# A change to a kernel

A Trainium2 kernel in raw Bass. Each change is traced through the code before it is run; then its result is given, and at the end why.

## The inputs

From the reference program:

~~~python
D_MODEL = 2048
BATCH = 1
SEQ = 256
DEPTH = 1
PLE_DIM = 256
D_FF = 5632
EPS = 1e-6
MLA_HEADS = 8
QK_NOPE = 128
QK_ROPE = 64
QK_HEAD = QK_NOPE + QK_ROPE
V_HEAD = 128
Q_LORA = 512
KV_LORA = 256
ROPE_BASE = 10000.0
Q_BLOCK = 128
MLA_OUT = MLA_HEADS * V_HEAD
MLA_IN = Q_LORA + KV_LORA + QK_ROPE
RWKV_HEAD = 64
RWKV_HEADS = 16
RWKV_DIM = RWKV_HEADS * RWKV_HEAD
DECAY_LORA = 64
AAA_LORA = 64
GATE_LORA = 128
GN_EPS = 64e-5
RWKV_IN = 3 * RWKV_DIM + DECAY_LORA + AAA_LORA + GATE_LORA
D_MIX = MLA_OUT + RWKV_DIM
D_IN = MLA_IN + RWKV_IN
kernel_name = "hymba_mla_rwkv7_macaron_ple"
~~~

The reference program's inputs, by name, type and shape:

~~~text
x: float32 [1, 256, 2048]
p: float32 [1, 1, 256, 256]
norm_ffn1: float32 [1, 2048]
w1_gate: float32 [1, 2048, 5632]
w1_up: float32 [1, 2048, 5632]
w1_down: float32 [1, 5632, 2048]
norm_mix: float32 [1, 2048]
w_in: float32 [1, 2048, 4160]
q_a_norm: float32 [1, 512]
w_q_b: float32 [1, 512, 1536]
kv_a_norm: float32 [1, 256]
w_kv_b: float32 [1, 256, 2048]
q_norm: float32 [1, 192]
k_norm: float32 [1, 192]
mu_shift: float32 [1, 3328]
w0: float32 [1, 1024]
w_w2: float32 [1, 64, 1024]
a0: float32 [1, 1024]
w_a2: float32 [1, 64, 1024]
w_g2: float32 [1, 128, 1024]
k_k: float32 [1, 1024]
k_a: float32 [1, 1024]
r_k: float32 [1, 16, 64]
ln_x_w: float32 [1, 1024]
ln_x_b: float32 [1, 1024]
w_out: float32 [1, 2048, 2048]
norm_ffn2: float32 [1, 2048]
w2_gate: float32 [1, 2048, 5632]
w2_up: float32 [1, 2048, 5632]
w2_down: float32 [1, 5632, 2048]
norm_ple: float32 [1, 2048]
w_ple_gate: float32 [1, 2048, 2048]
w_ple_proj: float32 [1, 256, 2048]
~~~

## The kernel

This version passes the check below. Parts that the changes do not touch are left out, as marked.

~~~python
from collections import namedtuple
from contextlib import ExitStack
import numpy as np
import concourse.bass as bass
from concourse import mybir
F32 = mybir.dt.float32
F32R = mybir.dt.float32r
U32 = mybir.dt.uint32
ALU = mybir.AluOpType
ACT = mybir.ActivationFunctionType
X_AXIS = mybir.AxisListType.X
P = 128
SEQ, D, FF, PLE = 256, 2048, 5632, 256
# ... lines 14 to 27 left out
NCHUNK = SEQ // CHUNK
COLS = 512
BLK = 2048
NFF = FF // COLS
FKT = COLS // P
RAW, WHI, WLO = 3, 3, 2
FFN_BLOCKS = 12 * NFF
FFN1 = 0
WIN = FFN1 + FFN_BLOCKS
WIN_CHUNKS = [(0, Q_LORA), (Q_LORA, KV_LORA + ROPE), (MLA_IN + 3 * RD, LORA)] + \
             [(MLA_IN + COLS * j, COLS) for j in (0, 2, 4, 1, 3, 5)]
NEARLY = 3
QB = WIN + 4 * NEARLY
KVB = QB + HEADS * QK // COLS
WIN2 = KVB + 2
LATE = 4 * (len(WIN_CHUNKS) - NEARLY)
WOUT = WIN2 + LATE
PROJ = WOUT + 16
FFN2 = PROJ + 2
GATE = FFN2 + FFN_BLOCKS
# ... lines 48 to 53 stand in the diff
    return BLK
LEVELS = (1, 2, 4, 8, 16, 32)
Front = namedtuple("Front", "aa sigw pin pinv pex kk bb k2 tmn")
def constant_table():
    s, t = np.arange(P)[:, None], np.arange(P)[None, :]
    same = (s // CHUNK) == (t // CHUNK)
    cs, ct = s % CHUNK, np.arange(CHUNK)[None, :]
    rate = -np.exp(-0.5)
    parts = {
        "ident": s == t,
        "cum_in": rate / 2 * (same & (s <= t)),
        "cum_ex": rate / 2 * (same & (s < t)),
        "cum_all": rate / 2 * ((s // CHUNK) == np.arange(2)[None, :]),
        "from_in": rate / 2 * (cs + 1.0),
        "half_from_inv": -rate / 2 * (cs + 1.0) - np.log(2.0),
        "from_ex": rate / 2 * cs,
        "from_all": np.full((P, 1), rate / 2 * CHUNK),
        "mask_b": np.concatenate([-1.0 * (cs < ct), cs <= ct], 1),
        "mask_k": np.concatenate([cs < ct, cs <= ct], 1),
# ... lines 73 to 90 left out
def hybrid_layer(nc, table, w, out):
    where = constant_table()[1]
    ctx = ExitStack()
    with ctx:
        base = [nc.sbuf_base + (-nc.sbuf_base) % 64]
# ... lines 96 to 101 left out
        def sb(name, shape, dt=F32, at=None):
            if at is None:
                at = base[0]
                base[0] += -(-size(shape) // 64) * 64
                assert base[0] <= limit, (name, base[0] - limit)
            return nc.alloc_sbuf_tensor_at(name, shape, dt, offset=at)
        RAW0 = base[0]
        raw = sb("raw", [P, RAW, BLK])
        WHI0 = base[0]
        whi = sb("whi", [P, WHI, BLK], F32R)
        wlo = sb("wlo", [P, WLO, BLK], F32R)
# ... lines 113 to 115 left out
        HT = base[0]
        hT_hi = sb("hT_hi", [P, FKT, SEQ], F32R)
        hT_lo = sb("hT_lo", [P, FKT, SEQ], F32R)
        con = sb("con", [P, table.shape[1]])
        gains = sb("gains", [P, 70])
        sums = sb("sums", [P, 16])
        rstd = sb("rstd", [P, 16])
        zeros = sb("zeros", [P, RWKV_IN // P])
        gate_step = sb("gate_step", [P, 3])
        R0 = base[0]
        def const(name):
            a, n = where[name]
            return con[:, a:a + n]
        def phase():
            base[0] = R0
        silu_g = sb("silu_g", [P, TT, COLS])
        h = sb("h", [P, TT, COLS])
        scratch = sb("scratch", [P, D])
        gain_rows = sb("gain_rows", [70, P])
        p_in = sb("p_in", [P, TT, PLE])
        proj = sb("proj", [P, TT, D])
# ... lines 137 to 142 stand in the diff
        kv = sb("kv", [P, TT, HEADS * (NOPE + VH)])
        ZM0 = base[0]
        zm = sb("zm", [P, TT, MLA_IN])
        sc0 = sb("sc0", [P, 4, P], at=ZM0)
        sc1 = sb("sc1", [P, 4, SEQ], at=ZM0 + 2048)
        krg = sb("krg", [P, TT, ROPE])
        gqk = sb("gqk", [P, 2, QK])
        ssq = sb("ssq", [P, 3, TT, HEADS])
        mx = sb("mx", [P, 2, 4])
        den = sb("den", [P, 2, 4])
        KR0 = base[0]
        kr = sb("kr", [P, TT, HEADS, ROPE])
        zl = sb("zl", [P, TT, LORA], at=KR0)
        pl = sb("pl", [P, TT, LORA], at=KR0 + 2048)
        T0 = base[0]
        qT = sb("qT", [P, 4, SEQ])
        kT = sb("kT", [P, 4, SEQ])
        qrT = sb("qrT", [P, 4, SEQ])
        krT = sb("krT", [P, 4, SEQ])
# ... lines 162 to 165 left out
        sq = sb("sq", [P, HEADS, QK], at=base[0])
        mla_end = base[0]
# ... lines 168 to 184 left out
        AB0 = base[0]
# ... lines 186 to 190 left out
        S = sb("S", [P, 2, RN])
        SP = sb("SP", [P, 2, RN])
# ... lines 193 to 200 left out
        assert base[0] >= mla_end
# ... lines 202 to 204 left out
        MU0 = base[0]
# ... lines 206 to 210 left out
        base[0] = WHI0
        zz_b = sb("zz_b", [P, TT, 3, 256])
        gc_b = sb("gc_b", [P, 3, 256])
        wl3_b = sb("wl3_b", [P, 3, 256])
        gg_third = sb("gg_third", [P, TT, 256])
        assert base[0] + 9 * 2048 <= WHI0 + 4 * BLK * (WHI + WLO)
        later_front = front_buffers(base[0], "")
        def out_gate(r):
            return (gg[:, 0, :, :], gg[:, 1, :, :], gg_third[:, :, :])[r % 3]
        def fr(r):
            return later_front if r else first_front
        ZZ, GC, WL = (zz_a, zz_b), (gc_a, gc_b), (wl3_a, wl3_b)
        z_dram = nc.dram_tensor("z_scratch", [SEQ + 1, RWKV_IN], F32, kind="Internal").ap()
        PS = ctx.enter_context(nc.psum_tensor("PS", [P, 8, COLS], F32))
        ident = const("ident")
        def sem(name):
            return ctx.enter_context(nc.semaphore(name))
        gain_loaded, ident_loaded, gains_loaded, con_loaded = map(
            sem, ("gain_loaded", "ident_loaded", "gains_loaded", "con_loaded"))
        x_loaded = [sem(f"x_loaded{q}") for q in range(4)]
# ... lines 231 to 236 stand in the diff
        qk_var, qk_rstd = sem("qk_var"), sem("qk_rstd")
        silu_ready, h_ready, h_turned, hT_hi_ready, hT_ready = map(
            sem, ("silu_ready", "h_ready", "h_turned", "hT_hi_ready", "hT_ready"))
        vec, pool_chain, zero_row = sem("vec"), sem("pool_chain"), sem("zero_row")
        z_evac, lora_stored, zero_stored = sem("z_evac"), sem("lora_stored"), sem("zero_stored")
        z_stored, z_shifted = sem("z_stored"), sem("z_shifted")
        lora_loaded, gqk_loaded = sem("lora_loaded"), sem("gqk_loaded")
        lora_mixed, lora_curved, lora_turned, lora_ready = map(sem, ("lora_mixed", "lora_curved", "lora_turned", "lora_ready"))
        lat_squares, lat_turned, lat_hi, lat_ready = map(sem, ("lat_squares", "lat_turned", "lat_hi", "lat_ready"))
        q_evac, kv_evac, q_squares, k_squares = map(sem, ("q_evac", "kv_evac", "q_squares", "k_squares"))
        q_roped, k_gained, k_scaled, qk_turned, qT_ready, kT_ready = map(
            sem, ("q_roped", "k_gained", "k_scaled", "qk_turned", "qT_ready", "kT_ready"))
        scored, neg_max, exps, probs_ready, probs_turned = map(
            sem, ("scored", "neg_max", "exps", "probs_ready", "probs_turned"))
        PT_ready, attended, ho_ready, head_hi, heads_out = map(sem, ("PT_ready", "attended", "ho_ready", "head_hi", "heads_out"))
        group_loaded = [sem(f"group_loaded{k}") for k in range(2)]
        first_loaded = sem("first_loaded")
        norm_loaded, lora_out, gates_ready, exps_ready = map(sem, ("norm_loaded", "lora_out", "gates_ready", "exps_ready"))
        kk_var, kk_pow, out_var, out_pow = map(sem, ("kk_var", "kk_pow", "out_var", "out_pow"))
        norm_used, front_ready, v_handed, turned, AR_a, AR_v = map(
            sem, ("norm_used", "front_ready", "v_handed", "turned", "AR_a", "AR_v"))
        bonus_ready, decayed, out_centred = map(sem, ("bonus_ready", "decayed", "out_centred"))
        kk_scaled, kk_squared, out_squared = map(sem, ("kk_scaled", "kk_squared", "out_squared"))
        ab_done, ak_done, ab_ready, ak_ready = map(sem, ("ab_done", "ak_done", "ab_ready", "ak_ready"))
        xinit, inv_q, inv_qs, inv_x = map(sem, ("xinit", "inv_q", "inv_qs", "inv_x"))
        low_ready, up_ready = sem("low_ready"), sem("up_ready")
        y_done, y_ready, w1_done, w1_ready, w2_done, w2_ready = map(
            sem, ("y_done", "y_ready", "w1_done", "w1_ready", "w2_done", "w2_ready"))
        ws_done, u_ready, rs_done, rs_copied, ds_done, s_ready, ou_done, ou_read = map(
            sem, ("ws_done", "u_ready", "rs_done", "rs_copied", "ds_done", "s_ready", "ou_done", "ou_read"))
        o_ready, o_turned = sem("o_ready"), sem("o_turned")
        proj_evac, p_loaded, p_turned, p_hi, p_ready, gate_ready, y_added, stored, first_tile_done = map(
            sem, ("proj_evac", "p_loaded", "p_turned", "p_hi", "p_ready", "gate_ready", "y_added", "stored", "first_tile_done"))
        block = ctx.enter_context(nc.Block())
# ... lines 271 to 280 stand in the diff
            if n >= BLOCKS:
                return
            wd = block_width(n)
            act.wait_ge(raw_loaded[n % RAW], 16 * (n // RAW + 1) + 64 * it)
# ... lines 285 to 292 stand in the diff
            if n >= WLO:
                dve.wait_ge(block_used, n - WLO + 1 + 12 * it)
# ... lines 295 to 301 stand in the diff
                    for g in range(len(banks)):
                        acc = PS[:, banks[g][t], 0:cols]
                        c = slice(j * wd + g * cols, j * wd + (g + 1) * cols)
# ... lines 305 to 311 stand in the diff
            return 4 + u if k == 2 and u < 2 else 2 + (u % 6 if k == 0 else u % 2)
        def turn_x(pe, k, units):
            for u in units:
                if k == 0 and u % 2 == 0:
                    pe.wait_ge(x_loaded[u // 2], 16)
                if k and u % 2 == 0:
                    pe.wait_ge(banks_read, (READ_FFN1 + 4 * NFF, READ_FFN2, READ_FFN2 + 4 * NFF)[k - 1] - 3 + u // 2)
                if u >= {0: 6, 2: 4}.get(k, 2):
                    pe.wait_ge(xT_ready, 8 * k + u - (1 if k else 5))
                for j in range(2):
                    for t in range(TT):
                        ins = nc.tensor.transpose(PS[:, turn_bank(k, u), j * SEQ + t * P:j * SEQ + (t + 1) * P],
                                                  x[:, t, (2 * u + j) * P:(2 * u + j + 1) * P], ident)
                ins.then_inc(xT_turned, 1)
        def xT_parts_hi(act, k, units):
            for u in units:
                act.wait_ge(xT_turned, 8 * k + u + 1)
                for j in range(2):
                    kt = 2 * u + j
                    ins = nc.scalar.activation(xT_hi[:, kt, :], PS[:, turn_bank(k, u), j * SEQ:(j + 1) * SEQ], ACT.Copy,
                                               scale=gains[:, 16 * k + kt:16 * k + kt + 1])
# ... lines 333 to 347 left out
        def h_turn(pe, f, i, it=0, b=6):
# ... lines 349 to 356 left out
        def down(pe, f, n, i, it=0, last=False, turn_next=False):
# ... lines 358 to 368 left out
        def first_products(pe):
            for j in range(FKT):
                pe.wait_ge(first_lo_ready if j < FKT // 2 else lo_ready, 1)
                for t in range(TT):
                    acc, c = PS[:, t, :], slice(j * COLS, (j + 1) * COLS)
                    a, b = xT_hi[:, j, t * P:(t + 1) * P], xT_lo[:, j, t * P:(t + 1) * P]
                    nc.tensor.matmul(acc, a, whi[:, 0, c], start=j == 0, stop=False)
                    nc.tensor.matmul(acc, a, wlo[:, 0, c], start=False, stop=False)
                    ins = nc.tensor.matmul(acc, b, whi[:, 0, c], start=False, stop=False)
            ins.then_inc(block_used, 1)
        def pe_columns(pe, f, n, i, it=0, turn_next=False):
# ... lines 380 to 386 left out
        def pe_ffn(pe, f, B):
            turn_x(pe, 2 * f, range(2 * f, 4))
            for s in range(4):
# ... lines 390 to 392 left out
                else:
                    products(pe, B + s, xT_hi, xT_lo, range(4 * s, 4 * s + 4), [(0, 1)], COLS, s == 0, s == 3)
# ... lines 395 to 401 left out
            for s in range(4):
                products(pe, B + 4 + s, xT_hi, xT_lo, range(4 * s, 4 * s + 4), [(2, 3)], COLS, s == 0, s == 3)
            with pe.Fori(0, NFF - 2) as it:
                pe_columns(pe, f, B + 8, 0, it)
            pe_columns(pe, f, B + FFN_BLOCKS - 16, NFF - 2, turn_next=True)
            down(pe, f, B + FFN_BLOCKS - 4, NFF - 1, last=True)
        def silu(act, f, B, it=0):
            act.wait_ge(block_used, B + 4 + 12 * it)
            for t in range(TT):
                ins = nc.scalar.activation(silu_g[:, t, :], PS[:, t, :], ACT.Silu, scale=rstd[:, 4 * f + t:4 * f + t + 1])
            ins.then_inc(silu_ready, 1)
        def hT_part_hi(act, f, i, it=0, dst=None, b=6):
            act.wait_ge(h_turned, NFF * f + i + 1 + it)
            nc.scalar.activation((dst or hT_hi)[:, :, :].rearrange("p (b j) s -> p b (j s)", b=2), PS[:, b:b + 2, :],
                                 ACT.Copy).then_inc(hT_hi_ready, 1)
        def act_start(act):
            nc.scalar.activation(gate_step[:, 2:3], gains[:, 0:1], ACT.Copy).then_inc(table_loaded, 1)
            xT_parts_hi(act, 0, (0, 1))
            act.wait_ge(raw_loaded[0], 16)
            for c, done in ((slice(0, BLK // 2), first_hi_ready), (slice(BLK // 2, BLK), hi_ready)):
                nc.scalar.activation(whi[:, 0, c], raw[:, 0, c], ACT.Copy).then_inc(done, 1)
# ... lines 423 to 425 left out
        def act_ffn(act, f, B):
# ... lines 427 to 430 left out
            for s in range(8):
                if f or s >= 2:
                    split_hi(act, B + s + 2)
# ... lines 434 to 437 left out
                if s == 4:
                    act.wait_ge(rstd_ready, 4 * f + 1)
                    silu(act, f, B)
            with act.Fori(0, NFF - 2) as it:
                for s in range(12):
                    split_hi(act, B + 8 + s + 2, it)
                    if s == 4:
                        hT_part_hi(act, f, 0, it)
                        silu(act, f, B + 8, it)
            n = B + FFN_BLOCKS - 16
# ... lines 448 to 454 left out
            for s in range(4):
                split_hi(act, B + FFN_BLOCKS - 4 + s + 2)
            xT_parts_hi(act, 2 * f + 1, range(4))
        def hidden(dve, f, n, i, it=0):
            dve.wait_ge(silu_ready, NFF * f + i + 1 + it)
            dve.wait_ge(block_used, n + 12 * it)
# ... lines 461 to 464 left out
        def hT_part_lo(dve, f, i, it=0, dst=None, hi=None, b=6):
# ... lines 466 to 469 left out
        def update_x(dve, n, j, factor, it=0):
            dve.wait_ge(block_used, n + 1 + 12 * it)
            b = 4 + 2 * (j % 2)
            for t in range(TT):
                ins = nc.vector.scalar_tensor_tensor(x[:, t, j * COLS:(j + 1) * COLS], PS[:, b + t, :], factor,
                                                     x[:, t, j * COLS:(j + 1) * COLS], ALU.mult, ALU.add)
            ins.then_inc(banks_read, 1)
        def dve_start(dve):
            xT_parts_lo(dve, 0, (0, 1))
            for c, begun, done in ((slice(0, BLK // 2), first_hi_ready, first_lo_ready), (slice(BLK // 2, BLK), hi_ready, lo_ready)):
                dve.wait_ge(begun, 1)
                nc.vector.tensor_tensor(wlo[:, 0, c], raw[:, 0, c], f32(whi[:, 0, c]), ALU.subtract).then_inc(done, 1)
# ... lines 482 to 484 left out
        def dve_columns(dve, f, n, i, it=0):
# ... lines 486 to 494 left out
        def dve_ffn(dve, f, B):
# ... lines 496 to 499 left out
            for s in range(8):
                if f or s >= 3:
                    split_lo(dve, B + s + 1)
# ... lines 503 to 510 left out
            split_lo(dve, B + 9)
            hidden(dve, f, B + 8, 0)
            with dve.Fori(0, NFF - 2) as it:
                dve_columns(dve, f, B + 8, 0, it)
                update_x(dve, B + 19, 3, 0.5, it)
                split_lo(dve, B + 8 + 12 + 1, it)
            n = B + FFN_BLOCKS - 16
# ... lines 518 to 521 left out
            for s in range(4):
                if s:
                    split_lo(dve, B + FFN_BLOCKS - 4 + s + 1)
                    update_x(dve, B + FFN_BLOCKS - 4 + s - 1, s - 1, 0.5)
            xT_parts_lo(dve, 2 * f + 1, (0, 1))
            update_x(dve, B + FFN_BLOCKS - 1, 3, 0.5)
# ... lines 528 to 612 left out
        def z_out(act, ci):
            act.wait_ge(block_used, win_block(ci) + 4)
# ... lines 615 to 617 left out
            for t in range(TT):
                dst = zm[:, t, 0:cols] if ci == 0 else zm[:, t, Q_LORA:MLA_IN] if ci == 1 else zl[:, t, :] if ci == 2 \
                    else zst[:, t, :]
                ins = nc.scalar.activation(dst, PS[:, z_banks(ci)[t], 0:cols], ACT.Copy, scale=rstd[:, 2 + t:3 + t])
            ins.then_inc(z_evac, 1)
        def act_w_in(act):
            xT_parts_hi(act, 1, (4, 5))
            def lat_hi_parts(kts):
                for kt in kts:
                    dst = hT_hi[:, kt, :] if kt < 4 else kvT_hi[:, kt - 4, :]
                    ins = nc.scalar.activation(dst, PS[:, kt // 2, (kt % 2) * SEQ:(kt % 2 + 1) * SEQ], ACT.Copy,
                                               scale=gains[:, 64 + kt:65 + kt])
# ... lines 630 to 655 left out
            for j in range(3):
                act.wait_ge(block_used, QB + j + 1)
                for t in range(TT):
                    ins = nc.scalar.activation(q[:, t, j * COLS:(j + 1) * COLS], PS[:, CHUNK_BANKS[(NEARLY + j) % 2][t], :],
                                               ACT.Copy, scale=rstd[:, 8 + t:9 + t])
                ins.then_inc(q_evac, 1)
                split_hi(act, QB + j + 3)
            for half in range(2):
                act.wait_ge(block_used, KVB + half + 1)
                for g in range(2):
                    for t in range(TT):
                        c = (2 * half + g) * COLS
                        ins = nc.scalar.activation(kv[:, t, c:c + COLS], PS[:, 4 * half + 2 * g + t, :], ACT.Copy,
                                                   scale=rstd[:, 10 + t:11 + t])
# ... lines 670 to 718 left out
        def factor(dve, col, n, per_dim):
            nc.vector.tensor_scalar(rstd[:, col:col + n], sums[:, col:col + n], 1.0 / per_dim, EPS, ALU.mult, ALU.add).then_inc(
# ... lines 721 to 723 left out
        def rope(dve, v, heads):
# ... lines 725 to 731 left out
            nc.vector.tensor_tensor(v2, r[2], r[3], ALU.add).then_inc(q_roped if heads > 1 else k_gained, 1)
        def dve_w_in(dve, front, with_decay):
# ... lines 734 to 757 left out
            for n in range(QB, WIN2):
                split_lo(dve, n + 1)
                if n == KVB:
# ... lines 761 to 764 left out
                    nc.vector.tensor_tensor(zl[:, :, :], zl[:, :, :], pl[:, :, :], ALU.add).then_inc(lora_mixed, 1)
            for b in range(LATE):
                if b < LATE - 1:
                    split_lo(dve, WIN2 + b + 1)
                if b == 1:
                    dve.wait_ge(block_used, WIN2)
# ... lines 771 to 790 left out
                if b == 18:
                    dve.wait_ge(attended, 2)
                    front(0, "key")
                    front(0, "key sum")
# ... lines 795 to 799 left out
                if b == 21:
                    front(0, "unit key")
                    front(0, "learned")
                    front(0, "read sum")
# ... lines 804 to 825 left out
        def pe_mla_scores(pe, it):
# ... lines 827 to 832 left out
            for hh in range(4):
                acc = PS[:, 2 + hh // 2, (hh % 2) * SEQ:(hh % 2 + 1) * SEQ]
                nc.tensor.matmul(acc, qT[:, hh, P:SEQ], kT[:, hh, :], start=True, stop=False)
                ins = nc.tensor.matmul(acc, qrT[:, hh, P:SEQ], krT[:, hh, :], start=False, stop=True)
# ... lines 837 to 860 left out
        def act_scale_k(act, it):
            act.wait_ge(k_gained, 1)
            act.wait_ge(qk_rstd, 1)
            for t in range(TT):
                for h in range(4 * it, 4 * it + 4):
                    ins = nc.scalar.activation(kv4[:, t, h, 0:NOPE], kv4[:, t, h, 0:NOPE], ACT.Copy, scale=ssq[:, 1, t, h:h + 1])
            ins.then_inc(k_scaled, 1)
        def act_scale_kr(act, it):
            act.wait_ge(lora_turned, 1)
            act.wait_ge(k_gained, 2)
            for t in range(TT):
                for h in range(4 * it, 4 * it + 4):
                    ins = nc.scalar.activation(kr[:, t, h, :], krg[:, t, :], ACT.Copy, scale=ssq[:, 1, t, h:h + 1])
            ins.then_inc(k_scaled, 1)
        def act_q_out(act, it):
            act.wait_ge(qk_turned, 2 * it + 1)
            nc.scalar.activation(qT[:, :, :].rearrange("p (b j) s -> p b (j s)", b=2), PS[:, 0:2, :], ACT.Copy).then_inc(qT_ready, 1)
            nc.scalar.activation(qrT[0:ROPE, :, :].rearrange("p (b j) s -> p b (j s)", b=2), PS[0:ROPE, 2:4, :], ACT.Copy).then_inc(qT_ready, 1)
        def act_k_out(act, it):
            act.wait_ge(qk_turned, 2 * it + 2)
            nc.scalar.activation(kT[:, :, :].rearrange("p (b j) s -> p b (j s)", b=2), PS[:, 0:2, :], ACT.Copy).then_inc(kT_ready, 1)
            nc.scalar.activation(krT[0:ROPE, :, :].rearrange("p (b j) s -> p b (j s)", b=2), PS[0:ROPE, 2:4, :], ACT.Copy).then_inc(kT_ready, 1)
        def act_exps(act, it):
            for i, sc in enumerate((sc0, sc1)):
                act.wait_ge(neg_max, 2 * it + i + 1)
                for hh in range(4):
                    ins = nc.scalar.activation(sc[:, hh, :], sc[:, hh, :], ACT.Exp, bias=mx[:, i, hh:hh + 1],
                                               scale=ssq[:, 0, i, 4 * it + hh:4 * it + hh + 1], accum_out=den[:, i, hh:hh + 1])
                ins.then_inc(exps, 1)
        def act_probs(act, it):
            for k in range(3):
                act.wait_ge(probs_turned, 3 * it + (k + 1 if k < 2 else 3))
                nc.scalar.activation(PT[k][:, :, :], PS[:, k, :].rearrange("p (h s) -> p h s", h=4), ACT.Copy).then_inc(PT_ready, 1)
        def act_heads(act, it):
            act.wait_ge(attended, it + 1)
            nc.scalar.activation(ho[:, 4 * it:4 * it + 4, :], PS[:, 0:2, :].rearrange("p b (j s) -> p (b j) s", j=2),
                                 ACT.Copy).then_inc(ho_ready, 1)
        def act_heads_hi(act):
            act.wait_ge(block_used, WOUT)
            act.wait_ge(ho_ready, 2)
            for it in range(2):
                nc.scalar.activation(xT_hi[:, 4 * it:4 * it + 4, :], ho[:, 4 * it:4 * it + 4, :], ACT.Copy).then_inc(head_hi, 1)
# ... lines 903 to 906 left out
        def dve_k(dve):
# ... lines 908 to 912 left out
            link(dve, nc.vector.tensor_tensor(ssq[:, 1, :, :], ssq[:, 1, :, :], ssq[:, 2, :, 0:1].broadcast_to([P, TT, HEADS]), ALU.add))
            nc.vector.tensor_scalar(ssq[:, 1, :, :], ssq[:, 1, :, :], 1.0 / QK, EPS, ALU.mult, ALU.add).then_inc(qk_var, 1)
# ... lines 915 to 919 left out
        def dve_q(dve):
            dve.wait_ge(q_squares, 2 * HEADS)
            nc.vector.tensor_scalar(ssq[:, 0, :, :], ssq[:, 0, :, :], 1.0 / QK, EPS, ALU.mult, ALU.add).then_inc(qk_var, 1)
# ... lines 923 to 925 left out
        def dve_mask(dve, it):
            rq = ssq[:, 0, :, 4 * it:4 * it + 4]
            for i, (sc, n) in enumerate(((sc0, P), (sc1, SEQ))):
# ... lines 929 to 931 left out
                link(dve, nc.vector.tensor_tensor(sc[:, :, :], src, const("causal")[:, SEQ - n:].unsqueeze(1).broadcast_to([P, 4, n]), ALU.add))
# ... lines 933 to 945 left out
            pool.wait_ge(pool_chain, pool_steps[0])
        def pool_mix(pool, ci):
            k = ci - NEARLY
            c = WIN_CHUNKS[ci][0] - MLA_IN
            pool.dma_start(muz[:, :], w["mu_shift"][c:c + COLS].unsqueeze(0).broadcast_to([P, COLS])).then_inc(z_shifted, 16)
            nc.gpsimd.memset(pvst[0:1, 0, :], 0.0).then_inc(zero_row, 1)
            pool.wait_ge(zero_row, k + 2)
            pool.wait_ge(z_evac, ci + 1)
            pool.dma_start(pvst[1:P, :, :], zst[0:P - 1, :, :]).then_inc(z_shifted, 16)
            pool.dma_start(pvst[0:1, 1, :], zst[P - 1:P, 0, :]).then_inc(z_shifted, 16)
            pool.wait_ge(z_shifted, 48 * (k + 1))
            pool_tt(pool, pvst[:, :, :], pvst[:, :, :], zst[:, :, :], ALU.subtract)
            pool_tt(pool, pvst[:, :, :], pvst[:, :, :], muz[:, :].unsqueeze(1).broadcast_to([P, TT, COLS]), ALU.mult)
            pool_tt(pool, zst[:, :, :], zst[:, :, :], pvst[:, :, :], ALU.add)
            pool.dma_start(z_dram[1:SEQ + 1, c:c + COLS].rearrange("(t p) c -> p t c", p=P), zst[:, :, :]).then_inc(z_stored, 16)
        def pool_aux(pool):
            pool.wait_ge(con_loaded, 16)
            nc.gpsimd.memset(zeros[:, :], 0.0).then_inc(zero_row, 1)
            pool.wait_ge(zero_row, 1)
# ... lines 965 to 970 stand in the diff
            pool.dma_start(gqk[:, 0, :], w["q_norm"].unsqueeze(0).broadcast_to([P, QK])).then_inc(gqk_loaded, 16)
            pool.dma_start(gqk[:, 1, :], w["k_norm"].unsqueeze(0).broadcast_to([P, QK])).then_inc(gqk_loaded, 16)
            for k in range(2):
                pool.wait_ge(var_ready, 3 + k)
                power(rstd[:, 8 + 2 * k:10 + 2 * k], "minus_half", rstd_ready)
            pool.wait_ge(z_evac, 3)
            pool.dma_start(z_dram[1:SEQ + 1, 3 * RD:].rearrange("(t p) c -> p t c", p=P), zl[:, :, :]).then_inc(lora_stored, 16)
            pool.wait_ge(lora_stored, 16)
            pool.wait_ge(zero_stored, 16)
            pool.dma_start(pl[:, :, :], z_dram[0:SEQ, 3 * RD:].rearrange("(t p) c -> p t c", p=P)).then_inc(lora_loaded, 16)
            for k in range(2):
                pool.wait_ge(qk_var, k + 1)
                power(ssq[:, 1 - k, :, :].rearrange("p t h -> p (t h)"), "minus_half", qk_rstd)
            pool.wait_ge(lora_mixed, 1)
            pool.wait_ge(block_used, QB + 3)
            for ci in range(NEARLY, NCH):
                pool_mix(pool, ci)
                if ci == NEARLY + 2:
                    pool.wait_ge(z_stored, 48)
# ... lines 990 to 1004 left out
        def pool_rwkv(pool):
# ... lines 1006 to 1008 left out
            def gate_ahead(r):
# ... lines 1010 to 1012 left out
                tt(b, b, bc_t(lnc[:, 1, :]), ALU.add)
            def finish(r):
# ... lines 1015 to 1025 left out
                tt(og[:, :, :], og[:, :, :], bonus[:, r % 2, :, :], ALU.add)
# ... lines 1027 to 1038 left out
        def z_loads(engine, r):
            for k in range(3):
                c = bass.ds(256 * r + k * RD, 256)
                engine.dma_start(ZZ[r % 2][:, :, k, :], z_dram[1:SEQ + 1, c].rearrange("(t p) c -> p t c", p=P)).then_inc(
                    loaded(r)[0], 16)
        def gate_loads(engine, r):
            gc, wl3 = GC[r % 2], WL[r % 2]
            cols = bass.ds(256 * r, 256)
            for k, (m, b) in enumerate((("w_w2", "w0"), ("w_a2", "a0"))):
                engine.dma_start(wl3[0:64, k, :], w[m][:, cols]).then_inc(loaded(r)[0], 16)
                engine.dma_start(wl3[64:65, k, :], w[b][cols].unsqueeze(0)).then_inc(loaded(r)[0], 16)
            engine.dma_start(wl3[:, 2, :], w["w_g2"][:, cols]).then_inc(loaded(r)[0], 16)
            for k, name in enumerate(("k_k", "k_a", "r_k")):
                v = w[name] if name != "r_k" else w[name].rearrange("h n -> (h n)")
                engine.dma_start(gc[:, k, :], v[cols].unsqueeze(0).broadcast_to([P, 256])).then_inc(loaded(r)[0], 16)
# ... lines 1054 to 1056 left out
        def sp_rwkv(sp):
            sp.wait_ge(block_used, WOUT)
# ... lines 1059 to 1190 left out
        def act_y(act, r):
            act.wait_ge(y_done, r + 1)
            nc.scalar.activation(Y[:, :, :].rearrange("p s c -> p (s c)"), PS[:, 0, :], ACT.Copy).then_inc(y_ready, 1)
        def pe_state(pe, r, nxt):
# ... lines 1195 to 1208 left out
            if nxt is not None:
                pe.wait_ge(exps_ready, 5 * nxt + 5)
            for c in range(NCHUNK):
# ... lines 1212 to 1245 left out
                if nxt is not None and c == 2:
# ... lines 1247 to 1249 left out
            if nxt is not None:
# ... lines 1251 to 1254 left out
            if nxt is not None:
# ... lines 1256 to 1267 left out
        def pe_rwkv(pe):
# ... lines 1269 to 1271 left out
            for it in range(GROUPS):
# ... lines 1273 to 1277 left out
                if nxt is not None:
# ... lines 1279 to 1286 left out
        def act_gates(act, r, part):
            act.wait_ge(lora_out, GATE_PARTS * r + part + 1)
            one, two = PS[:, gate_bank(r, 0), :], PS[:, gate_bank(r, 1), :]
            if part == 0:
                for src, dst in ((one, fr(r).sigw), (two, fr(r).aa)):
                    nc.scalar.activation(dst[:, :, :], tiles(src), ACT.Tanh, scale=0.5).then_inc(gates_ready, 1)
            elif part == 1:
                nc.scalar.activation(fr(r).pinv[:, :, :], tiles(one), ACT.Exp, bias=const("half_from_inv"), scale=-1.0).then_inc(exps_ready, 1)
# ... lines 1295 to 1300 left out
            else:
                if r >= 3:
                    act.wait_ge(o_ready, r - 2)
                nc.scalar.activation(out_gate(r), tiles(two), ACT.Copy).then_inc(exps_ready, 1)
        def act_alpha(act, r):
            act.wait_ge(turned, 4 * r + 1)
            nc.scalar.activation(ART[:, :, :, 0, :], PS[:, 3, :].rearrange("p (a t c) -> p a t c", a=2, t=TT), ACT.Copy).then_inc(AR_a, 1)
        def act_scores(act, r, before):
            act.wait_ge(turned, 4 * r + 3)
            nc.scalar.activation(BT[:, :, :], PS[:, 3, :].rearrange("p (a c) -> p a c", a=2), ACT.Copy).then_inc(AR_a, 1)
            act.wait_ge(turned, 4 * r + 4)
            nc.scalar.activation(KT[:, :, :], PS[:, 2, :].rearrange("p (a c) -> p a c", a=2), ACT.Copy).then_inc(AR_a, 1)
            if before is not None:
                act.wait_ge(ou_done, 2 * before + 2)
            nc.scalar.activation(X[:, :, :], const("ident_chunk").unsqueeze(1).broadcast_to([P, 8, CHUNK]), ACT.Copy).then_inc(xinit, 1)
            act.wait_ge(*loaded(r))
            nc.scalar.activation(vv[:, :, :], ZZ[r % 2][:, :, 2, :], ACT.Copy).then_inc(v_handed, 1)
# ... lines 1318 to 1325 left out
        def act_inverse(act, r, levels):
            for n in levels:
                l = INV[n]
                for h in range(2):
                    act.wait_ge(inv_q, 10 * r + 2 * n + h + 1)
                    nc.scalar.activation(even_cols(Q[:, 4 * h:4 * h + 4, :], l),
                                         even_cols(PS[:, HALF_BANKS[h][0], 0:256].rearrange("p (s c) -> p s c", s=4), l),
                                         ACT.Copy).then_inc(inv_qs, 1)
# ... lines 1334 to 1349 left out
        def act_state(act, r, nxt):
            for t in range(TT):
                act.wait_ge(w2_done, 2 * r + t + 1)
                nc.scalar.activation(U[:, t, :], PS[:, 6 + t, 0:256], ACT.Copy, scale=-1.0).then_inc(w2_ready, 1)
            act.wait_ge(w1_done, r + 1)
            nc.scalar.activation(W1T[:, :, :, :].rearrange("p a t (c n) -> p c (a t) n", c=2),
                                 PS[:, 4:6, 0:256].rearrange("p c (x n) -> p c x n", x=4), ACT.Copy).then_inc(w1_ready, 1)
            if r:
                act_out(act, r - 1)
            for c in range(1, NCHUNK):
                if c < NCHUNK - 1:
                    act.wait_ge(s_ready, 3 * r + c)
                    for pr in range(2):
                        ins = nc.scalar.activation(SP[:, pr, :], S[:, pr, :], ACT.Copy, scale=pc[:, r % 2, pr, c:c + 1])
                    ins.then_inc(decayed, 1)
                if c % 2:
                    act.wait_ge(rs_done, 2 * r + c // 2 + 1)
                    tokens = half(1) if c == 1 else slice(0, P)
                    nc.scalar.activation(oo[tokens, c // 2, :].rearrange("p (pr par n) -> p par pr n", pr=2, par=2),
                                         PS[tokens, 1:3, (c // 2) * P:(c // 2 + 1) * P].rearrange("p b (pr n) -> p b pr n", pr=2),
                                         ACT.Copy).then_inc(rs_copied, 1)
                if c == 3:
                    act.wait_ge(ou_done, 2 * r + 1)
                    nc.scalar.activation(oo[half(0), 0, :], PS[half(0), 6, 0:256], ACT.Copy).then_inc(rs_copied, 1)
                if nxt is not None and c == 2:
                    act_alpha(act, nxt)
        def act_out(act, r):
            act.wait_ge(o_turned, r + 1)
            nc.scalar.activation(xT_hi[:, bass.ds(2 * r + HEADS, 2), :], PS[:, 3, :].rearrange("p (a s) -> p a s", a=2),
                                 ACT.Copy).then_inc(head_hi, 1)
        def act_rwkv(act):
# ... lines 1381 to 1384 left out
            for it in range(GROUPS):
# ... lines 1386 to 1388 left out
                if nxt is not None:
# ... lines 1390 to 1393 left out
        def dve_rwkv(dve):
# ... lines 1395 to 1399 left out
            def front(r, step):
# ... lines 1401 to 1406 left out
                elif step == "key sum":
# ... lines 1408 to 1413 left out
                elif step == "key share":
# ... lines 1415 to 1417 left out
                    chain(v.scalar_tensor_tensor(tmn[:, :, :], aa[:, :, :], -1.0, bc_t(gc[:, 1, :]), ALU.add, ALU.mult))
                elif step == "own key":
                    chain(v.scalar_tensor_tensor(k2[:, :, :], tmn[:, :, :], 2.0, k_, ALU.add, ALU.mult))
# ... lines 1421 to 1425 left out
                elif step == "learned":
                    chain(v.scalar_tensor_tensor(bb[:, :, :], aa[:, :, :], 1.0, kk[:, :, :], ALU.add, ALU.mult))
# ... lines 1428 to 1431 left out
                elif step == "read sum":
# ... lines 1433 to 1466 left out
            def inverse(r, levels, nxt, before, heads=False):
                for n in levels:
                    l, last = INV[n], n == len(INV) - 1
                    for h in range(2):
# ... lines 1471 to 1482 left out
                        if nxt is not None and h == 1:
                            for step in {2: ("key", "key share"), 3: ("key sum", "own key"), 4: ("unit key",)}[n]:
# ... lines 1485 to 1490 left out
                        if before is not None and (n, h) == (0, 1):
                            out_spread(before)
                            front(r, "read")
                        if before is not None and (n, h) == (1, 1):
                            front(r, "read gain")
                            front(r, "read sum")
            def state(r, nxt):
                dve.wait_ge(w2_ready, 2 * r + 2)
                for c in range(NCHUNK):
# ... lines 1500 to 1505 left out
                    if nxt is not None and c:
                        with_decay(nxt, c - 1 if c < NCHUNK - 1 else NCHUNK - 1)
                    if c < NCHUNK - 1:
# ... lines 1509 to 1512 left out
                        else:
                            dve.wait_ge(decayed, 2 * r + c)
                            for pr in range(2):
                                ins = v.scalar_tensor_tensor(S[:, pr, :], PS[:, 0, pr * RN:(pr + 1) * RN], pc[:, r % 2, pr, c:c + 1],
                                                             SP[:, pr, :], ALU.mult, ALU.add)
                            ins.then_inc(s_ready, 1)
                    if c == 0 and nxt is not None:
# ... lines 1520 to 1523 left out
                    if c == 2 and nxt is not None:
                        with_decay(nxt, 2)
            def add_inner(r, t):
# ... lines 1527 to 1529 left out
                v.tensor_tensor(oo[tokens, t, :], oo[tokens, t, :], PS[tokens, 6 + t, 0:256], ALU.add).then_inc(ou_read, 1)
# ... lines 1531 to 1537 left out
            def out_spread(r):
# ... lines 1539 to 1544 left out
                v.tensor_scalar(hsg[:, 1, :], hsg[:, 1, :], 1.0 / RN, GN_EPS, ALU.mult, ALU.add).then_inc(out_var, 1)
            def out_last(r):
# ... lines 1547 to 1549 left out
                tt(og[:, :, :], og[:, :, :], bonus[:, r % 2, :, :], ALU.add)
# ... lines 1551 to 1557 left out
            dve.wait_ge(block_used, QB + 3)
# ... lines 1559 to 1561 left out
            inverse(0, EARLY, None, None, True)
            for it in range(GROUPS):
                nxt = it + 1 if it < GROUPS - 1 else None
                inverse(it, LATER, nxt, None)
                state(it, nxt)
                if nxt is not None:
                    reads_out(nxt)
                add_inner(it, 0)
                add_inner(it, 1)
                if nxt is not None:
                    scores(nxt)
                    out_centre(it)
                    inverse(nxt, EARLY, None, it)
            out_centre(GROUPS - 1)
            out_spread(GROUPS - 1)
            out_last(GROUPS - 1)
            split_lo(dve, WOUT + 2)
            out_lo(GROUPS - 1)
        LAST_PIECES = [(0, slice(D - COLS, D)), (1, slice(D - COLS, D - COLS // 2)), (1, slice(D - COLS // 2, D))]
        def cols_of(name, c, n, k0, k1):
# ... lines 1582 to 1588 stand in the diff
                    a, b = xT_hi[:, 12 + j, t * P:(t + 1) * P], xT_lo[:, 12 + j, t * P:(t + 1) * P]
                    nc.tensor.matmul(acc, a, whi[:, n % WHI, c], start=False, stop=False)
                    nc.tensor.matmul(acc, a, wlo[:, n % WLO, c], start=False, stop=False)
                    ins = nc.tensor.matmul(acc, b, whi[:, n % WHI, c], start=False, stop=j == 3)
                ins.then_inc((first_tile_done, block_used)[t], 1)
        @block.sync
        def _(sp):
            sp.dma_start(ident, table[:, 0:P]).then_inc(ident_loaded, 16)
            sp.dma_start(gain_rows[0:16, :], w["norm_ffn1"].rearrange("(k p) -> k p", p=P)).then_inc(gain_loaded, 16)
            def load_x(q):
                c = slice(q * COLS, (q + 1) * COLS)
                sp.dma_start(x[:, :, c], w["x"].rearrange("(t p) c -> p t c", p=P)[:, :, c]).then_inc(x_loaded[q], 16)
            load_x(0)
            def ffn_loads(B, g, u, d):
                def up_or_gate(name, n, c, it=0):
                    for s in range(4):
                        if n == FFN1 and s:
                            load_x(s)
                        load_block(sp, n + s, w[name].rearrange("(k p) n -> p k n", p=P)[:, 4 * s:4 * s + 4, c], it)
# ... lines 1608 to 1610 left out
                up_or_gate(g, B, slice(0, COLS))
                up_or_gate(u, B + 4, slice(0, COLS))
                with sp.Fori(0, NFF - 1) as it:
                    c = bass.ds(it * COLS + COLS, COLS)
                    up_or_gate(g, B + 8, c, it)
                    up_or_gate(u, B + 12, c, it)
                    downs(B + 16, bass.ds(it * FKT, FKT), it)
                downs(B + FFN_BLOCKS - 4, slice((NFF - 1) * FKT, NFF * FKT))
            ffn_loads(FFN1, "w1_gate", "w1_up", "w1_down")
# ... lines 1620 to 1637 left out
            ffn_loads(FFN2, "w2_gate", "w2_up", "w2_down")
# ... lines 1639 to 1641 left out
            for j in range(3):
                sp.wait_ge(y_added, j + 1)
                sp.dma_start(out[:, j * COLS:(j + 1) * COLS].rearrange("(t p) c -> p t c", p=P),
                             x[:, :, j * COLS:(j + 1) * COLS]).then_inc(stored, 16)
            for k, (t, c) in enumerate(LAST_PIECES):
                sp.wait_ge(y_added, 4 + k)
                sp.dma_start(out[t * P:(t + 1) * P, c], x[:, t, c]).then_inc(stored, 16)
            sp.wait_ge(stored, 16 * (3 + len(LAST_PIECES)))
        @block.gpsimd
        def _(pool):
            for k, (name, n) in enumerate((("norm_mix", 16), ("norm_ffn2", 16), ("norm_ple", 16),
                                           ("q_a_norm", 4), ("kv_a_norm", 2))):
                a = (16, 32, 48, 64, 68)[k]
                pool.dma_start(gain_rows[a:a + n, :], w[name].rearrange("(k p) -> k p", p=P)).then_inc(gains_loaded, 16)
            pool.wait_ge(x_loaded[3], 16)
            pool.dma_start(con[:, P:], table[:, P:]).then_inc(con_loaded, 16)
            pool_aux(pool)
            pool.wait_ge(heads_out, 2 + GROUPS)
            pool.dma_start(p_in[:, :, :], w["p"].rearrange("(t p) c -> p t c", p=P)).then_inc(p_loaded, 16)
# ... lines 1661 to 1666 stand in the diff
            pe.wait_ge(gain_loaded, 16)
            nc.tensor.transpose(PS[:, 7, 0:16], gain_rows[0:16, :], ident[0:16, 0:16]).then_inc(gains_turned, 1)
            pe_ffn(pe, 0, FFN1)
            pe_w_in(pe)
            pe_rwkv(pe)
            pe.wait_ge(heads_out, 2 + GROUPS)
            for n in range(3, 16):
                if n in (8, 12):
                    pe.wait_ge(banks_read, READ_OUT + n // 4 - 1)
                w_out_block(pe, n)
                if n == 14:
                    pe.wait_ge(banks_read, READ_OUT + 3)
                    turn_x(pe, 2, range(2))
                if n == 8:
                    pe.wait_ge(p_loaded, 16)
                    for kt in range(2):
                        for t in range(TT):
                            ins = nc.tensor.transpose(PS[:, 0, kt * SEQ + t * P:kt * SEQ + (t + 1) * P], p_in[:, t, kt * P:(kt + 1) * P], ident)
                    ins.then_inc(p_turned, 1)
# ... lines 1686 to 1691 left out
            pe_ffn(pe, 1, FFN2)
# ... lines 1693 to 1709 left out
        def _(act):
            act.wait_ge(banks_read, 1)
            act_ffn(act, 0, FFN1)
            act_w_in(act)
            act_rwkv(act)
            for s in range(1, 16):
                split_hi(act, WOUT + s + 2)
                if s == 8:
                    act.wait_ge(p_turned, 1)
                    nc.scalar.activation(hT_hi[:, 0:2, :], PS[:, 0, :].rearrange("p (k s) -> p k s", k=2), ACT.Copy).then_inc(p_hi, 1)
            act.wait_ge(block_used, WOUT + 16)
            xT_parts_hi(act, 2, range(2))
            for half in range(2):
                split_hi(act, PROJ + half + 2)
                act.wait_ge(block_used, PROJ + half + 1)
                for g in range(2):
                    for t in range(TT):
                        c = (2 * half + g) * COLS
                        ins = nc.scalar.activation(proj[:, t, c:c + COLS], PS[:, 4 * half + 2 * g + t, :], ACT.Copy)
                ins.then_inc(proj_evac, 1)
            act_ffn(act, 1, FFN2)
            def gate_out(j):
                act.wait_ge(block_used, GATE + 4 * j + 4)
                if j >= 2:
                    act.wait_ge(y_added, j - 1)
                for t in range(TT):
                    ins = nc.scalar.activation(gate_s[:, j % 2, t, :], PS[:, CHUNK_BANKS[j % 2][t], :], ACT.Sigmoid,
                                               scale=rstd[:, 6 + t:7 + t])
# ... lines 1738 to 1749 left out
            for t, c in LAST_PIECES:
                act.wait_ge((first_tile_done, block_used)[t], (1, GATE + 16)[t])
                nc.scalar.activation(gate_s[:, 1, t, c.start - D + COLS:c.stop - D + COLS],
                                     PS[:, CHUNK_BANKS[1][t], c.start - D + COLS:c.stop - D + COLS],
                                     ACT.Sigmoid, scale=rstd[:, 6 + t:7 + t]).then_inc(gate_ready, 1)
        @block.vector
        def _(dve):
# ... lines 1757 to 1759 left out
            dve_ffn(dve, 0, FFN1)
# ... lines 1761 to 1773 left out
            dve_ffn(dve, 1, FFN2)
            def add_y(j):
# ... lines 1776 to 1778 left out
                nc.vector.tensor_tensor(x[:, :, c], x[:, :, c], gate_s[:, j % 2, :, :], ALU.add).then_inc(y_added, 1)
# ... lines 1780 to 1788 left out
            for k, (t, c) in enumerate(LAST_PIECES):
# ... lines 1790 to 1792 left out
                nc.vector.tensor_tensor(x[:, t, c], x[:, t, c], g, ALU.add).then_inc(y_added, 1)
# ... lines 1794 to 1813 left out
~~~

## The check

Each version is built for the chip and then run in the instruction-level simulator with its race detector on. The run must end, and the outputs must be finite and agree with the reference within bounds. A version can fail by a data race, a semaphore race, a deadlock, NaN or inf, wrong values, a read of memory that it has not written, or a refusal by the build. The simulator fills memory that was never written with NaN and refuses most reads of bytes that still belong to an earlier tile.

## Change 1, to the kernel above

~~~diff
--- before.py
+++ after.py
@@ -48,6 +48,16 @@
 BLOCKS = GATE + 16
 def win_block(ci):
     return WIN + 4 * ci if ci < NEARLY else WIN2 + 4 * (ci - NEARLY)
+ADDED = (2, 8)
+def added_slot(n):
+    for base in (FFN1, FFN2):
+        if 8 <= n - base < FFN_BLOCKS - 4 and (n - base - 8) % 12 in ADDED:
+            return ADDED.index((n - base - 8) % 12)
+    return None
+def added_before(n, k):
+    return sum(added_slot(m) == k for m in range(n))
+def lo_count(n):
+    return n - added_before(n, 0) - added_before(n, 1)
 def block_width(n):
     if WIN <= n < QB:
         return 4 * WIN_CHUNKS[(n - WIN) // 4][1]
@@ -137,6 +147,7 @@
         gate_s = sb("gate_s", [P, 2, TT, COLS])
         last_hT_hi = sb("last_hT_hi", [P, FKT, SEQ], F32R)
         last_hT_lo = sb("last_hT_lo", [P, FKT, SEQ], F32R)
+        added_lo = sb("added_lo", [P, 2, BLK], F32R)
         phase()
         lora_t = sb("lora_t", [P, 3, SEQ])
         q = sb("q", [P, TT, HEADS * QK])
@@ -231,6 +242,7 @@
         first_hi_ready, first_lo_ready, table_loaded = map(sem, ("first_hi_ready", "first_lo_ready", "table_loaded"))
         raw_loaded = [sem(f"raw_loaded{k}") for k in range(RAW)]
         hi_ready, lo_ready, block_used = map(sem, ("hi_ready", "lo_ready", "block_used"))
+        neg_ready, lo_added = [sem(f"neg_ready{k}") for k in range(2)], [sem(f"lo_added{k}") for k in range(2)]
         gains_turned, banks_read = sem("gains_turned"), sem("banks_read")
         xT_turned, xT_hi_ready, xT_ready = map(sem, ("xT_turned", "xT_hi_ready", "xT_ready"))
         squares, var_ready, rstd_ready = sem("squares"), sem("var_ready"), sem("rstd_ready")
@@ -271,10 +283,18 @@
         def f32(t):
             return t.bitcast(F32)
         READ_FFN1, READ_OUT, READ_FFN2 = 2, 2 + 4 * NFF, 6 + 4 * NFF
+        def wait_lo(engine, n, it=0):
+            k = added_slot(n)
+            if k is None:
+                engine.wait_ge(lo_ready, lo_count(n + 1) + (12 - len(ADDED)) * it)
+            else:
+                engine.wait_ge(lo_added[k], 16 * added_before(n + 1, k) + 16 * it)
+        def lo_of(n):
+            return wlo[:, n % WLO, :] if added_slot(n) is None else added_lo[:, added_slot(n), :]
         def load_block(sp, n, src, it=0):
             kt, c = src.shape[1], src.shape[2]
             if n >= RAW:
-                sp.wait_ge(lo_ready, n - RAW + 1 + 12 * it)
+                wait_lo(sp, n - RAW, it)
             sp.dma_start(raw[:, n % RAW, 0:kt * c].rearrange("p (k c) -> p k c", k=kt), src).then_inc(
                 raw_loaded[n % RAW], 16)
         def split_hi(act, n, it=0):
@@ -285,8 +305,21 @@
             if n >= WHI:
                 act.wait_ge(block_used, n - WHI + 1 + 12 * it)
             nc.scalar.activation(whi[:, n % WHI, 0:wd], raw[:, n % RAW, 0:wd], ACT.Copy).then_inc(hi_ready, 1)
+            k = added_slot(n)
+            if k is not None:
+                if added_before(n, k):
+                    act.wait_ge(block_used, n - 12 + 1 + 12 * it)
+                nc.scalar.activation(added_lo[:, k, :], raw[:, n % RAW, :], ACT.Copy, scale=-1.0).then_inc(neg_ready[k], 1)
+        def add_lo(pool, n):
+            k = added_slot(n)
+            pool.wait_ge(neg_ready[k], added_before(n + 1, k))
+            pool.dma_start(f32(added_lo[:, k, :]), raw[:, n % RAW, :], accum_op=ALU.add).then_inc(lo_added[k], 16)
+        def pool_ffn(pool, B):
+            for n in range(B, B + FFN_BLOCKS):
+                if added_slot(n) is not None:
+                    add_lo(pool, n)
         def split_lo(dve, n, it=0):
-            if n >= BLOCKS:
+            if n >= BLOCKS or added_slot(n) is not None:
                 return
             wd = block_width(n)
             dve.wait_ge(hi_ready, n + 1 + 12 * it)
@@ -295,7 +328,8 @@
             nc.vector.tensor_tensor(wlo[:, n % WLO, 0:wd], raw[:, n % RAW, 0:wd], f32(whi[:, n % WHI, 0:wd]),
                                     ALU.subtract).then_inc(lo_ready, 1)
         def products(pe, n, hi, lo, kts, banks, cols, first, last, it=0):
-            pe.wait_ge(lo_ready, n + 1 + 12 * it)
+            wait_lo(pe, n, it)
+            lo_part = lo_of(n)
             wd = cols * len(banks)
             for j, kt in enumerate(kts):
                 for t in range(TT):
@@ -305,7 +339,7 @@
                         st, en = first and j == 0, last and j == len(kts) - 1
                         a, b = hi[:, kt, t * P:(t + 1) * P], lo[:, kt, t * P:(t + 1) * P]
                         nc.tensor.matmul(acc, a, whi[:, n % WHI, c], start=st, stop=False)
-                        nc.tensor.matmul(acc, a, wlo[:, n % WLO, c], start=False, stop=False)
+                        nc.tensor.matmul(acc, a, lo_part[:, c], start=False, stop=False)
                         ins = nc.tensor.matmul(acc, b, whi[:, n % WHI, c], start=False, stop=en)
             ins.then_inc(block_used, 1)
         def turn_bank(k, u):
@@ -965,6 +999,7 @@
             pool.dma_start(z_dram[0, :].rearrange("(p c) -> p c", p=P), zeros[:, :]).then_inc(zero_stored, 16)
             pool.wait_ge(var_ready, 1)
             power(rstd[:, 0:2], "minus_half", rstd_ready)
+            pool_ffn(pool, FFN1)
             pool.wait_ge(var_ready, 2)
             power(rstd[:, 2:4], "minus_half", rstd_ready)
             pool.dma_start(mul[:, :], w["mu_shift"][3 * RD:].unsqueeze(0).broadcast_to([P, LORA])).then_inc(lora_loaded, 16)
@@ -1582,7 +1617,7 @@
             return w[name].rearrange("(k p) n -> p k n", p=P)[:, k0:k1, c:c + n]
         def last_products(pe):
             n = GATE + 15
-            pe.wait_ge(lo_ready, n + 1)
+            wait_lo(pe, n)
             for t in range(TT):
                 for j in range(4):
                     acc, c = PS[:, CHUNK_BANKS[1][t], :], slice(j * COLS, (j + 1) * COLS)
@@ -1661,6 +1696,8 @@
             for k in range(2):
                 pool.wait_ge(var_ready, 5 + k)
                 power(rstd[:, 4 + 2 * k:6 + 2 * k], "minus_half", rstd_ready)
+                if k == 0:
+                    pool_ffn(pool, FFN2)
         @block.tensor
         def _(pe):
             pe.wait_ge(ident_loaded, 16)
~~~

### Trace

1. The diff in order.
- `ADDED`, `added_slot`, `added_before` and `lo_count` pick blocks by number and recount `lo_ready`.
- `added_lo` is `[P, 2, BLK]` F32R, 16384 bytes per partition, in the FFN phase region.
- `neg_ready[2]` and `lo_added[2]` are four new semaphores.
- `wait_lo` and `lo_of` select a semaphore and an operand; `load_block` waits through `wait_lo`.
- `split_hi` gains a second activation with `scale=-1.0`. `add_lo` and `pool_ffn` issue accumulating DMAs. `split_lo` skips the chosen blocks.
- `products` and `last_products` take the new wait, and `products` takes `lo_part`.
- `pool_aux` calls `pool_ffn(pool, FFN1)` after the first power. The last gpsimd part calls `pool_ffn(pool, FFN2)` after the `k == 0` power.

2. Numbers. NFF is 11 and FFN_BLOCKS 132. WIN=132, QB=144, KVB=147, WIN2=149, WOUT=173, PROJ=189, FFN2=191, GATE=323, BLOCKS=339. In FFN1 slot 0 holds blocks 10, 22, ..., 118 and slot 1 holds 16, 28, ..., 124, ten each. FFN2 starts at 201 and 207.

3. Does a rolled loop keep one static choice valid? The ACT loop covers 10..21 plus 12·it, it 0..8, so the highest block is 117, inside the limit of 128. The loader runs it 0..9 over 8..19, ending at 127. The period of 12 equals the modulus in `added_slot`, and divides by RAW=3 and WLO=2. Static block 5, the predecessor of load 8, has no slot, and 17 at it=1 has residue 9, also none. Static and dynamic choices agree.

4. Do the `lo_ready` counts fit? Block 11 waits for `lo_count(12)` = 12-1 = 11, which is the number of increments from blocks 0..9 and 11. At it=1 block 23 waits for 21; direct count: 24 minus blocks 10, 16, 22 gives 21. Block 127 as 24-20 style check: 128-20 = 108 increments. For the last block 338, `lo_count(339)` = 339-40 = 299, and 40 blocks are skipped. The counts agree. (The phrase about block 127 is just 128 minus 20.)

5. Do the `lo_added` counts fit? Block 10 waits for 16·1, block 22 for 32, block 118 (static) for 16·10 = 160. Block 201 waits for 176. Each DMA adds 16. Can two DMAs of one slot mix their partial increments? Block 22's DMA waits `neg_ready[0]` >= 2, which ACT raises after `block_used` >= 22-3+1 = 20. PE had waited the full 16 for block 10 before that. There is no mixing, and the two slots have separate semaphores.

6. In the loop, `added_before(10, 0)` is 0, so the extra `block_used` wait is not emitted even for it=1..8. Can ACT then overwrite `added_lo[:, 0, :]` while PE reads block 10? The earlier line `act.wait_ge(block_used, n - WHI + 1 + 12 * it)` asks 20 at block 22, and block 10 needs only 11. The missing wait was redundant.

7. Raw reuse. Load 13 overwrites raw slot 1, read by block 10's two activations and by the DMA. SP waits `lo_added[0]` >= 16, the full completion count. The DMA waited for the negation's completion, and ACT is a strict FIFO, so both reads precede it. Load 14 waits for block 11's `lo_ready`. No read remains open.

8. PE on block 10 formerly learned of `whi` through DVE. Now the chain is hi activation, negation, `neg_ready`, DMA, `lo_added`. The first activation precedes the one carrying the increment on the same engine. `wlo` reuse: block 12 waits `block_used` >= 11, and slot 0 was last block 8.

9. Did PE depend on DVE order at blocks +2 or +8 for PSUM banks? Block +2 continues banks 0 and 1 with no start. Block +8 opens banks 4 and 5, last read by the previous column's `update_x` with j=2. That stands before `split_lo(B+21)`, and PE has waited for lo counts through +15 by then. Later down blocks are not skipped. The body of `down` is left out, so its use of `products` and its explicit `hT_ready` wait cannot be confirmed.

10. Deadlock? Pool needs `var_ready` 1 before its first add; that belongs to the first FFN norm, needed already by `silu`. ACT reaches block 10 only in its loop. Load 13 waits on the add of 10, which needs no load after raw 10. In FFN1 the next pool work is `var_ready` 2, a norm after FFN1. In FFN2 the power for `var_ready` 5 comes first, and 6 after all adds. Blocks 118 and 124 must get `split_hi` in the tail: the printed loop ends at 117 and the last four calls begin at 130, so the left-out lines cover 118..129. No cycle appears.

11. Values: ACT writes -round(raw), the same rounding as `whi` with the sign flipped, and the DMA adds raw, giving raw - hi as before. The result is not rounded to F32R by its last writer, unlike `wlo`. The residue is short, so the numeric change is tiny. Could the build refuse an F32R matmul operand last written as F32? The Trainium skill does not say; this remains a risk.

12. DMA legality: the page "DMA: Bandwidth & Descriptors" ties accumulate to GpSimd, which issues it, and says a float32r destination always casts; `f32(...)` makes it plain fp32 on both sides. A row is 2048 elements, the stated CCE maximum. Its warning about another access to the destination during an accumulate is met: ACT wrote before and PE reads after the full count.

13. Space and aliasing. The printed FFN phase names sum to 51712 bytes, 68096 with `added_lo`. Printed MLA buffers alone reach about 67 KiB-thousand, i.e. 67392 bytes without the left-out ones, and the RWKV layout asserts at least `mla_end`. The limit is not threatened. Of the printed MLA names, the new bytes, 51712..68096, overlap `kT`, `qrT`, `krT` and `sq`. Their printed writes follow `qk_turned`, long after block 124. The writer of partitions 64..127 of `qrT` is left out; no printed line of `pool_aux` or the start routines puts it before FFN1 ends. For FFN2, block 201 needs `block_used` >= 199, after all RWKV consumption by W_out.

14. Weighing: every printed chain closes. The riskiest new access is ACT's rewrite of `added_lo` inside the loop, closed by the `n - WHI + 1` wait. Remaining risks are a refusal over the F32-written matmul operand, and an early zeroing of overlapped bytes in unseen lines. The forecast is a pass.

Verdict before the run: it passes the check (chance of passing: 74 in 100).

### Result

The version passed the check. It also gave the right result on a Trainium2 chip.

## Why change 1 passed

A near version failed with a data race:

~~~text
RaceCondition: Single-core race (core 0)
WRITE(raw_49) without proper synchronization with prior op READ(raw_49) which is Activation instruction #44, but this WRITE is only synchronized with Activation instructions through #42. The current op is SDMA packets on HWDGE queue of SP (qSPDynamicHW) engines 0,1,2,3,4,5,6,7,8,9,10,11,12,13,14,15 (#26 on engine 0).
Prior Instruction I-6975 : ACT Activation out=[dt.float32r@added_lo_72_set:[[4096, 128], [1, 2048]]] in=[dt.float32@raw_49_set+4096:[[6144, 128], [1, 2048]], 0, -1, 0] func=ActivationFunctionType.Copy  update:S[neg_ready0]++1
[cut]
~~~

From that version to this one:

~~~diff
--- before.py
+++ after.py
@@ -49,5 +49,5 @@
 def win_block(ci):
     return WIN + 4 * ci if ci < NEARLY else WIN2 + 4 * (ci - NEARLY)
-ADDED = (9, 11)
+ADDED = (2, 8)
 def added_slot(n):
     for base in (FFN1, FFN2):
~~~

The fragile place is the rolled load loop. `wait_lo(sp, n - RAW, it)` chooses its semaphore once, from the static `n`. The first three loads of the body, 8, 9 and 10, name blocks 5, 6 and 7. These lie below the `8 <= n - base` bound, so they always wait on `lo_ready`. At `it` = 1 they stand for blocks 17, 18 and 19, and on every trip from then on for residues 9, 10 and 11. `ADDED = (2, 8)` keeps those residues on the ordinary path. Load 20 waits for `lo_count(6) + 10` = 16, exactly `lo_count(18)` = 18 - 2.

With `ADDED = (9, 11)` block 17 is an added block, but load 20 still waits for `lo_ready` 16. Blocks 0 to 16 all count there, so block 15 meets it, and neither the negation nor the accumulate of block 17 is awaited. The message fits: the read is at `raw_49_set+4096`, raw slot 2 (17 % 3), its output is the first half of `added_lo`, and it raises `neg_ready0`. The write is an SP DMA. It does not print the block, so load 20 is the likely writer.

The deciding rule comes from the code: inside a `Fori` the Python choice is frozen, so it must be right for every trip. The pages on DMA require the wait on completion.

The trace in hindsight. The forecast was right. Step 3 decided it: "Static block 5, the predecessor of load 8, has no slot, and 17 at it=1 has residue 9, also none." That is the place where the near version broke. Blocks 6 and 7 (residues 10 and 11) were not written out. Step 14 named the rewrite of `added_lo` as the riskiest access, which is not where the near version broke. Steps 9, 10 and 13 rested partly on left-out lines: the body of `down`, the ACT tail for blocks 118 to 129, and the writer of the upper half of `qrT`. The result settles step 11's doubt for this kernel: the build takes this F32R matmul operand, last written through an F32 view by the accumulating DMA from `raw`, and the chip gave the right result. It also settles the feared overlap.

To carry over. When a choice of semaphore depends on a block number inside a rolled loop, compare the static number with the block it stands for on the second trip, above all where an offset such as `n - RAW` reaches back before the loop.
